# A change to a kernel

A Trainium2 kernel in Tile. Each change is traced through the code before it is run; then its result is given, and at the end why.

## The inputs

From the reference program:

~~~python
D_MODEL = 1024
BATCH = 1
SEQ = 1024
DEPTH = 2
DEC_BATCH = 8
DEC_SEQ = 4
PAST_LEN = 4096
PAGE_SIZE = 128
N_AB = (DEPTH + 1) // 2
N_C = DEPTH // 2
GLA_HEADS = 4
GLA_DK = 64
GLA_DV = 128
GLA_RANK = 16
GLA_TAU = 16.0
GLA_CHUNK = 64
MLA_HEADS = 8
MLA_Q_LORA = 256
MLA_KV_LORA = 256
MLA_NOPE = 64
MLA_ROPE = 32
MLA_V = 64
MLA_SCALE = (MLA_NOPE + MLA_ROPE) ** -0.5
ROPE_THETA = 10000.0
Q_BLOCK = 128
CONV_W = 31
D_FF = 4 * D_MODEL
EPS = 1e-6
GLA_QK_W = GLA_HEADS * GLA_DK
GLA_V_W = GLA_HEADS * GLA_DV
MLA_OUT_W = MLA_HEADS * MLA_V
D_MIX_OUT = GLA_V_W + MLA_OUT_W
SPLIT_POINTS = (GLA_QK_W,
                2 * GLA_QK_W,
                2 * GLA_QK_W + GLA_V_W,
                2 * GLA_QK_W + GLA_V_W + GLA_RANK,
                2 * GLA_QK_W + 2 * GLA_V_W + GLA_RANK,
                2 * GLA_QK_W + 2 * GLA_V_W + GLA_RANK + MLA_Q_LORA)
D_IN = SPLIT_POINTS[-1] + MLA_KV_LORA + MLA_ROPE
kernel_name = 'hybrid_gla_mla_conformer_decode_step'
~~~

The reference program's inputs, by name, type and shape:

~~~text
x_prompt: float32 [1, 1024, 1024]
x_sample: float32 [8, 4, 1024]
cache_kv: float32 [1, 320, 128, 256]
cache_kr: float32 [1, 320, 128, 32]
state_gla: float32 [1, 8, 4, 64, 128]
state_conv: float32 [1, 8, 30, 1024]
page_table: int32 [8, 32]
norm_mix: float32 [2, 1024]
norm_mlp: float32 [2, 1024]
norm_final: float32 [1024]
w_in: float32 [1, 1024, 2096]
w_gate_a2: float32 [1, 16, 256]
b_gate_a: float32 [1, 256]
gla_norm: float32 [1, 128]
mla_q_norm: float32 [1, 256]
mla_kv_norm: float32 [1, 256]
w_uq: float32 [1, 256, 768]
w_ukv: float32 [1, 256, 1024]
w_out_ab: float32 [1, 1024, 1024]
w_pw1: float32 [1, 1024, 2048]
b_pw1: float32 [1, 2048]
w_dw: float32 [1, 31, 1024]
b_dw: float32 [1, 1024]
conv_ln_g: float32 [1, 1024]
conv_ln_b: float32 [1, 1024]
w_pw2: float32 [1, 1024, 1024]
b_pw2: float32 [1, 1024]
w_up: float32 [2, 1024, 4096]
w_down: float32 [2, 4096, 1024]
~~~

## The kernel

This version passes the check below. Parts that the changes do not touch are left out, as marked.

~~~python
import numpy as np
from contextlib import ExitStack
import concourse.bass as bass
import concourse.tile as tile
from concourse import mybir
F32 = mybir.dt.float32
F32R = mybir.dt.float32r
BF = mybir.dt.bfloat16
I32 = mybir.dt.int32
AF = mybir.ActivationFunctionType
OP = mybir.AluOpType
AX = mybir.AxisListType
D = 1024
KD = D // 128
SEQ = 1024
NB = 8
TS = 4
NS = NB * TS
T = SEQ + NS
CH = 352
NCH = T // CH
# ... lines 22 to 31 left out
CW = 31
# ... lines 33 to 38 left out
def consts():
# ... lines 40 to 57 left out
    pos = np.concatenate([np.arange(SEQ), PAST + np.tile(np.arange(TS), NB)]).astype(np.float32)
    inv = np.power(np.float32(10000.0), -np.arange(0, ROPE, 2, dtype=np.float32) / np.float32(ROPE))
    ang = pos[:, None] * inv[None, :].astype(np.float32)
    ang = np.concatenate([ang, ang], axis=-1).T
    r = np.ones((128, T), np.float32)
# ... lines 63 to 65 left out
UNITS = ([("akr",)] + [("in", 128, c) for c in (0, 128, 256, 384)] + [("in", 256, c, i) for c in (512, 768) for i in range(2)] +
         [("in", 128, c) for c in range(1040, 2064, 128)] + [("out", 128, c) for c in range(0, D, 128)] +
         [("up%d" % l, 128, c) for l in range(2) for c in range(0, DFF, 128)] +
         [("down%d" % l, 256, c, b) for l in range(2) for b in range(8) for c in range(0, D, 256)] +
         [("p1", 128, c) for c in range(0, 2 * D, 128)] + [("p2", 128, c) for c in range(0, D, 128)])
UNIT = {u: i for i, u in enumerate(UNITS)}
def layout(inputs):
# ... lines 73 to 85 left out
    d["w_ukT"] = d["w_uk"].T
# ... lines 87 to 91 left out
    for l in range(2):
        src["up%d" % l], src["down%d" % l] = inputs["w_up"][l], inputs["w_down"][l]
# ... lines 94 to 102 left out
OUTS = {"y": (128, KD, T), "kv": (128, 2, T), "kr": (ROPE, T), "gla_prompt": (1, 1, 4, 64, 128),
        "gla_sample": (1, 8, 4, 64, 128), "conv_prompt": (128, KD, CW - 1), "conv_sample": (128, KD, NB, CW - 1)}
def result(o):
# ... lines 106 to 108 left out
    y, kv, kr = rows(o["y"]), rows(o["kv"]), np.ascontiguousarray(o["kr"].T)
    return (y[NS:].reshape(1, SEQ, D), y[:NS].reshape(NB, TS, D), kv[:SEQ].reshape(1, 1, SEQ, LAT),
            kr[:SEQ].reshape(1, 1, SEQ, ROPE), o["gla_prompt"], rows(o["conv_prompt"]).reshape(1, 1, CW - 1, D),
            kv[SEQ:].reshape(1, NB, TS, LAT), kr[SEQ:].reshape(1, NB, TS, ROPE), o["gla_sample"],
            rows(o["conv_sample"]).reshape(1, NB, CW - 1, D))
def program(tc, A):
    with ExitStack() as ctx:
        _program(ctx, tc, A)
def _program(ctx, tc, A):
# ... lines 118 to 137 left out
    sb = ctx.enter_context(tc.tile_pool(name="sb", bufs=1))
# ... lines 139 to 143 left out
    def TY(cols=1, n="y"):
        return sb.tile([128, cols], F32, name=nm(n), tag="y", bufs=24)
# ... lines 146 to 156 left out
                setattr(self, tag, tagged(p, tag, *size) if size else p)
            for tag, (bufs, banks) in psum.items():
                setattr(self, tag, tagged(q, tag, bufs, 512 * banks))
        def close(self):
            self.cm.close()
    def mm(o, l, r, start=True, stop=True):
        pe.matmul(o, lhsT=l, rhs=r, start=start, stop=stop)
    def f(ap):
        return ap.bitcast(F32)
    flip = [0]
    def evac(out, in_):
        flip[0] ^= 1
        if flip[0]:
            act.copy(out, in_)
        else:
            dve.tensor_copy(out, in_)
    ident = sb.tile([128, 128], F32, name="ident")
    ones = sb.tile([128, 128], F32, name="ones")
    dve.memset(ones, 1.0)
    act.copy(TY(), ones[:, 0:1])
    par = sb.tile([128, P_DW], F32, name="par")
    parh = sb.tile([128, P_DW], F32, name="parh")
    sp.dma_start(par, A["par"][:, :P_DW])
    def tr(out, in_, k=128, p0=0):
        pe.transpose(out, in_, ident[p0:p0 + k, p0:p0 + k])
    toks = [(i * 128, 128) for i in range(8)] + [(SEQ, NS)]
    chunks = [(c * CH, CH) for c in range(NCH)]
    ABC = (0, 1, 2)
    def cs_(c):
        return slice(c * CH, c * CH + CH)
    def rsqrt_ops(ss, div, np_, n, tmp, res=None):
        h, t = (tmp(n, n="rs")[:np_, :n] for _ in range(2))
        y = (res or tmp)(n, n="ry")[:np_, :n]
        yield y
        yield dve.tensor_scalar(h, ss, 1.0 / div, EPS, op0=OP.mult, op1=OP.add)
        yield dve.tensor_scalar(t.bitcast(I32), h.bitcast(I32), 1, None, op0=OP.logical_shift_right)
        yield dve.tensor_scalar(y.bitcast(I32), t.bitcast(I32), -1.0, float(0x5f3759df), op0=OP.mult, op1=OP.add)
        yield dve.tensor_scalar(h, h, -0.5, None, op0=OP.mult)
        for _ in range(3):
            yield dve.tensor_tensor(t, y, y, OP.mult)
            yield dve.tensor_tensor(t, t, h, OP.mult)
            yield dve.scalar_tensor_tensor(y, t, 1.5, y, op0=OP.add, op1=OP.mult)
    def rsqrt(*a):
        return list(rsqrt_ops(*a))[0]
    def pinned(o, l, r, start=True, stop=True):
        tc.keep_in_program_order(pe.matmul(o, lhsT=l, rhs=r, start=start, stop=stop))
    def spread(y, n, ps, prod=mm):
        w, hb = n // 4, 512 if prod is pinned else n // 2
        p = ps()
        for g in range(4):
            o = hb * (g // 2) + w * (g % 2)
            prod(p[:, o:o + w], ident[:, 32 * g:32 * g + 1].to_broadcast([128, 128]), y)
        return p
    def rstd(x, n, div, tmp, ps, prod=mm, res=None):
        w = n // 4
        p = ps()
        for g in range(4):
            prod(p[32 * g:32 * g + 32, :w], ones[:, :32], x[:, g * w:g * w + w])
        return spread(rsqrt(p[:, :w], div, 128, w, tmp, res), n, ps, prod)
    class Weights:
        def __init__(self):
# ... lines 218 to 223 stand in the diff
            return range(i, i + len(us))
        def load(self, upto):
            while self.ir < min(upto, len(self.units)):
                r = self.tile(1024, n="wr")
                sp.dma_start(r, A["w"][UNIT[self.units[self.ir]]])
                if self.units[self.ir] == ("akr",):
                    v = r.rearrange("p (k m) -> p k m", m=128)[:, :, 96:112]
                    dve.tensor_scalar(v, v, -1.0, None, op0=OP.mult)
                self.raw[self.ir] = r
                self.ir += 1
        def split(self, upto):
            self.load(upto)
# ... lines 236 to 254 stand in the diff
        for i, k in enumerate(ks):
            for j, (a, b) in enumerate(((0, 0), (1, 0), (0, 1))):
                mm(out, wsel(a, k), xs[b][k][:, c0:c0 + n],
                   start=i == 0 and j == 0, stop=i == len(ks) - 1 and j == 2)
    def wsel(hl, w=128, off=0):
        return lambda part, k: hl[part][:, k * w + off:k * w + off + 128]
    gmix = [par[:, P_MIX + 8 * l:P_MIX + 8 * l + 8] for l in range(2)]
    gmlp = [par[:, P_MLP + 8 * l:P_MLP + 8 * l + 8] for l in range(2)]
    BGQ, credit = [], [0.0]
    def pump(us):
        credit[0] += us
        while BGQ and BGQ[0][0] <= credit[0]:
            cost, fn = BGQ.pop(0)
            credit[0] -= cost
            if callable(fn):
                pinned_(fn)()
        if not BGQ:
            credit[0] = 0.0
    def flush(c):
        if c in [x[1] for x in BGQ]:
            while BGQ[0][1] is not c:
                fn = BGQ.pop(0)[1]
                if callable(fn):
                    pinned_(fn)()
            BGQ.pop(0)
    chains, done, busy = {}, {}, dict(pe=0.0, dve=0.0, act=0.0, pool=0.0)
    def stage(chain, name, fn, subs, deps=()):
        chains.setdefault(chain, []).append((name, fn, subs, deps))
    def emit_next(wait):
        best = None
        for c, q in chains.items():
            if q and all(d in done for d in q[0][3]):
                ready = max([0.0] + [done[d] for d in q[0][3]])
                if wait or ready <= busy["pe"] + (PE_SLACK if q[0][2][0][0] == "pe" else OTHER_SLACK):
                    if best is None or ready < best[0]:
                        best = ready, c
        if best is None:
            return False
        t, c = best
        name, fn, subs, _ = chains[c].pop(0)
        for e, cost in subs:
            if e in busy:
                busy[e] = t = max(t, busy[e]) + cost
                t += 0.15
            else:
                t += cost
        done[name] = t
        pinned_(fn)()
        return True
    def beat(pe_us, **other):
        busy["pe"] += pe_us
        for e, us in other.items():
            busy[e] = max(busy[e], busy["pe"]) + us
        while emit_next(False):
            pass
    def finish(names):
        while any(n not in done for n in names):
            if not emit_next(True):
                raise ValueError
            busy["pe"] = max(busy["pe"], min(busy["pe"] + 1.0, max(done.values())))
    keep_cm = ExitStack()
    keep = keep_cm.enter_context(tc.tile_pool(name="keep", bufs=1, reuse_waits="tile"))
    TK = tagged(keep, "k", 7, T)
# ... lines 318 to 321 left out
    idx = keep.tile([128, NB, NU], I32, name="idx")
    identb, maskb = keep.tile([128, 128], BF, name="identb"), keep.tile([128, 128], BF, name="maskb")
    kr = keep.tile([128, T], F32, name="kr")
    cnew = keep.tile([128, LAT], F32, name="cnew")
    ph = Phase("A", dict(T=(30, T), vs=(2, 256), s=(5, CH), rs=(2, 3 * CH // 4), ry=(3, CH // 4), yl=(1, 3 * CH // 4), E=(2, 832), rq=(2, 1152), ek=(2, 256),
                         ak=(2, 384), jk=(2, 128), S=(2, 128), ss=(2, 16), acc=(3, CH), sb=()), dict(b=(2, 1), g=(6, 1)))
    TT, SM, PS, PG = ph.T, ph.s, ph.b, ph.g
    W.tile = TT
    R = ph.sb.tile([128, T], F32, name="R")
    lvf = ph.sb.tile([128, O_NM - O_LV], F32, name="lvf")
    lvm = lvf.bitcast(I32)
    vbm = bcst[:, O_VB - O_NM:O_VB - O_NM + NB]
    rtok = ph.sb.tile([128, 9], F32, name="rtok")
    def tables():
        mkf, pt = SM(128, n="mkf"), SM(NB * NPG, I32, n="pt")
        nc.scalar.dma_start(mkf, A["const"][:, O_MM:O_MM + 128])
        nc.scalar.dma_start(pt, A["page_table"].rearrange("b u -> (b u)")[None, :].to_broadcast([128, NB * NPG]))
        pool.tensor_copy(identb, ident)
        pool.tensor_copy(maskb, mkf)
        for s in range(4):
            r = slice(32 * s, 32 * s + 32)
            dve.tensor_scalar(idx[r], pt[r].rearrange("p (b u s) -> p b u s", b=NB, s=4)[:, :, :, s], 32.0,
                              iota[r], op0=OP.mult, op1=OP.add)
    st = {}
    IT = 1.0 / 16.0
    X = [[TT(T, F32R, n="xh") for k in range(KD)], [TT(T, F32R, n="xl") for k in range(KD)]]
    raw = {}
    def load_x(c):
        raw[c] = []
        for k0, n in ((0, 3), (3, 3), (6, 2)):
            r = TT(n="xr")
            sp.dma_start(r[:, :n * CH].rearrange("p (k t) -> p k t", k=n), A["x"][:, k0:k0 + n, cs_(c)])
            raw[c] += [r[:, i * CH:i * CH + CH] for i in range(n)]
    def prep(c, *beside):
# ... lines 356 to 358 left out
        for k in range(KD):
            hi, lo, g = X[0][k][:, cs_(c)], X[1][k][:, cs_(c)], gmix[0][:, k:k + 1]
            x = raw[c][k]
            act.activation(hi, x, AF.Copy, scale=g)
            dve.scalar_tensor_tensor(lo, x, g, f(hi), op0=OP.mult, op1=OP.subtract)
# ... lines 364 to 372 left out
        raw.pop(c)
    def factor(c):
        p, w = st.pop(("ss", c)), CH // 4
        ops = rsqrt_ops(p[:, :w], float(D), 128, w, ph.rs, ph.ry)
        y = next(ops)
        yield from ops
        yield act.copy(R[:, cs_(c)], spread(y, CH, PG)[:, :CH])
# ... lines 380 to 385 left out
    def unit(us, ev, **other):
        hl = []
        def chunk(c):
            c0, n = chunks[c]
            p = PS()
            prod(p[:, :n], wsel(hl[0]), X, c0, n)
            ev(p[:, :n], c0, n, c)
            beat(24 * 0.15, **(other or dict(dve=0.45)))
        return [(us if c == 0 else [], lambda *h, c=c: (hl.extend(h), chunk(c))) for c in ABC]
# ... lines 395 to 406 left out
    def gate_setup():
        w2 = st["w2"] = ph.E(256, n="w2")
        pool.memset(w2, 0.0)
        nc.gpsimd.dma_start(w2[:16], A["w_gate_a2"][0])
# ... lines 411 to 413 left out
        pool.memset(rst[:, SEQ:].rearrange("p (c w) -> p c w", w=TS)[:, :, 0:1], 0.0)
    def gate_log():
# ... lines 416 to 418 left out
        for j in range(2):
            bias = par[:, P_BG + j:P_BG + j + 1]
            for c0, n in chunks:
                p = PS()
                mm(p[:, :n], w2[:, 128 * j:128 * j + 128], akr[:, c0:c0 + n])
                dve.tensor_scalar(xa[j][:, c0:c0 + n], p[:, :n], bias, 0.0, op0=OP.add, op1=OP.min)
                act.activation(la[j][:, c0:c0 + n], p[:, :n], AF.Abs, bias=bias)
        for j in range(2):
            act.activation(la[j], la[j], AF.Exp, scale=-1.0)
        for j in range(2):
            act.activation(la[j], la[j], AF.Ln, bias=ones[:, 0:1])
            dve.tensor_tensor(la[j], xa[j], la[j], OP.subtract)
            dve.tensor_tensor_scan(st["B"][j], rst, la[j], 0.0, op0=OP.mult, op1=OP.add)
    def do_kr():
        akr = st.pop("akr")
        rp = TT(n="rope")
        sp.dma_start(rp[64:128], A["rope"][64:128])
        pool.tensor_tensor(akr[64:128], akr[64:128], rp[64:128], OP.mult)
        for c0, n in chunks:
            p = PS()
            mm(p[:, :n], sel, akr[:, c0:c0 + n])
            act.copy(kr[:, c0:c0 + n], p[:, :n])
# ... lines 441 to 449 left out
    def do_v(j):
        hls = []
        def row(i):
# ... lines 453 to 457 left out
            for k in range(KD):
                w = hls[k // 4]
                for x, (a, b) in enumerate(((0, 0), (1, 0), (0, 1))):
                    mm(p[:n, :256], X[a][k][:, t0:t0 + n], w[b][:, (k % 4) * 256:(k % 4) * 256 + 256],
                       start=k == 0 and x == 0, stop=k == KD - 1 and x == 2)
            act.activation(v[i // 4][:n, (i % 4) * 256:(i % 4) * 256 + 256], p[:n, :256], AF.Copy, scale=rtok[:n, i:i + 1])
            beat(24 * 0.11, act=0.3)
        us = [("in", 256, 512 + 256 * j, i) for i in range(2)]
        return [(us if i == 0 else [], lambda *h, i=i: (hls.extend(h), row(i))) for i in range(9)]
    def vrow(i, j, h, n=128):
        return st["v", j][i // 4][:n, (i % 4) * 256 + h * 128:(i % 4) * 256 + h * 128 + 128]
    def do_lat(name, j):
        if j == 0:
            st[name, "acc"], st["cz" if name == "c" else "Q"] = {}, [] if name == "c" else [[], []]
        def ev(p, c0, n, c):
            if c == 0:
                if name == "c":
                    st["cz"].append(TK(n="cz"))
                else:
                    for part in range(2):
                        st["Q"][part].append(TK(T, F32R, n="q"))
            z = st["cz"][j][:, c0:c0 + n] if name == "c" else SM(n="z")
            dve.tensor_tensor(z, p, R[:, c0:c0 + n], OP.mult)
            if name == "q":
                hi, lo = (st["Q"][part][j][:, c0:c0 + n] for part in range(2))
                act.copy(hi, z)
                dve.tensor_tensor(lo, z, f(hi), OP.subtract)
# ... lines 485 to 487 left out
            else:
                a, s = st[name, "acc"][c], SM(n="sq")
                act.activation(s, z, AF.Square)
                pool.tensor_tensor(a, a, s, OP.add)
        return unit(w1((1808 if name == "c" else 1552) + 128 * j), ev, **(dict(dve=0.45, act=0.4) if name == "c" else dict(dve=0.9, act=0.8)))
    def do_g(h):
        def ev(p, c0, n, c):
# ... lines 495 to 497 left out
            act.activation(th, s, AF.Tanh, scale=0.5)
            dve.scalar_tensor_tensor(g[:, c0:c0 + n], th, 1.0, s, op0=OP.add, op1=OP.mult)
# ... lines 500 to 504 left out
    def level_exp(B, n, nl, e):
        o, offs = 0, []
        for ls in GRP:
# ... lines 508 to 511 left out
            for l in ls:
# ... lines 513 to 516 left out
                if l == 0:
                    pool.tensor_tensor(e[:, o:o + n // 2].rearrange("p (b w) -> p b w", w=1), br, ref, OP.subtract)
                    o += n // 2
                else:
                    el, er = halves(e[:, o:o + n], hb)
                    pool.tensor_tensor(el, ref, bl, OP.subtract)
                    pool.tensor_tensor(er, br, ref, OP.subtract)
                    o += n
            act.activation(e[:, o0:o], e[:, o0:o], AF.Exp, scale=IT)
# ... lines 526 to 543 left out
    def gla_item(j, i):
        cs = slice(128 * i, 128 * i + 128)
        z = {}
        def exps():
# ... lines 548 to 553 left out
            pool.tensor_tensor(kd, B[:, 127:128].to_broadcast([128, 128]), B, OP.subtract)
            act.activation(eb, B, AF.Exp, scale=IT)
            act.activation(kd, kd, AF.Exp, scale=IT)
            z["e"] = level_exp(B, 128, 7, ph.E(n="e"))
            pool.tensor_tensor(kd, kd, kk, OP.mult)
        def scale():
# ... lines 560 to 563 left out
            for h, r in enumerate(HR):
                pool.memset(dq[HR[1 - h], h, :], 0.0)
                act.copy(dq[r, h, :], qq[r])
# ... lines 567 to 577 left out
        def masks():
# ... lines 579 to 581 left out
            act.copy(ak[:, 256:384], b3[:, 128:256])
# ... lines 583 to 600 left out
        def state():
# ... lines 602 to 605 left out
            if i:
                dve.scalar_tensor_tensor(sn, st["S", j], ek[:, 127:128], su, op0=OP.mult, op1=OP.add)
# ... lines 608 to 611 left out
            act.copy(o, z.pop("o")[:, :256])
# ... lines 613 to 615 left out
            if i == 7:
                sp.dma_start(A["gla_prompt"][0, 0, 2 * j:2 * j + 2].rearrange("h d v -> (h d) v"), sn)
        return dict(exps=exps, scale=scale, scores=scores, masks=masks, outs=outs, state=state)
    def gla_norm(j, half):
# ... lines 620 to 622 left out
        def scale(i):
            def go():
                for h in range(2):
                    o = st["ot", j][half][:, 256 * i + 128 * h:256 * i + 128 * h + 128]
                    act.activation(o, o, AF.Copy, scale=z["r"][:, 2 * i + h:2 * i + h + 1])
# ... lines 628 to 636 left out
        return root, [scale(i) for i in range(4)], back(0), back(1)
    def gla_sample(j):
        b4 = lambda y: y.rearrange("p (b t) -> p b t", t=TS)
        v2 = lambda y: y.rearrange("p (b v) -> p b v", b=2)
        sin, sout = A["state_gla"][0], A["gla_sample"][0]
        z = {}
        def exps():
            B, kk, qq = (y[:, SEQ:T] for y in (st["B"][j], st["k", j], st["q", j]))
# ... lines 645 to 647 left out
            qe = sx[:, 128:192].rearrange("p (b h t) -> p b h t", b=NB, h=2)
            dq = two(sx[:, 64:128])
            pool.memset(sx[:, 64:192], 0.0)
            act.activation(e, B, AF.Exp, scale=IT)
            pool.tensor_tensor(b4(kd), b4(B)[:, :, 3:4].to_broadcast([128, NB, TS]), b4(B), OP.subtract)
            act.activation(kd, kd, AF.Exp, scale=IT)
            z["e"] = level_exp(B, 32, 2, sx[:, 192:256])
            for h, r in enumerate(HR):
                act.copy(dq[r, h, :], qq[r])
# ... lines 657 to 659 left out
            for h, r in enumerate(HR):
                sp.dma_start(z["s0"][r].rearrange("p (b v) -> p b v", b=NB), sin[:, 2 * j + h].rearrange("b d v -> d b v"))
            z["ebl"] = TY(NB, n="ebl")
            dve.tensor_copy(z["ebl"][:, :, None], b4(e)[:, :, 3:4])
        def scores():
            kk = st["k", j][:, SEQ:T]
# ... lines 666 to 672 left out
        def masks():
# ... lines 674 to 676 left out
            act.copy(ak[:32, 64:192], b1[:32, 256:384])
# ... lines 678 to 684 left out
        def states(b0):
            def go():
                s0 = z["s0"][:, 128 * b0:128 * b0 + 256]
                qe = z["sx"][:, 128:192].rearrange("p (b h t) -> p b h t", b=NB, h=2)
# ... lines 689 to 691 left out
                for b in (b0, b0 + 1):
                    mm(oo[:, :, TS * b:TS * b + TS], v2(s0)[:, b - b0], qe[:, b])
# ... lines 694 to 699 left out
                dve.tensor_tensor(s0, s0, p[:, :256], OP.add)
                if b0 == NB - 2:
                    for h, r in enumerate(HR):
                        nc.gpsimd.dma_start(sout[:, 2 * j + h].rearrange("b d v -> d b v"),
                                            z["s0"][r].rearrange("p (b v) -> p b v", b=NB))
            return go
        def outs():
# ... lines 707 to 711 left out
            act.copy(o, oo)
            dve.tensor_tensor(o, o, oi, OP.add)
            sq = z.pop("sx")[:, 192:256]
            act.activation(sq, o, AF.Square)
            r = rstd(sq, 64, 128.0, ph.rs, PG, res=ph.ry)
            dve.scalar_tensor_tensor(o, o, parh[:, P_GN:P_GN + 1], r[:, :64], op0=OP.mult, op1=OP.mult)
        def gate():
            o = two(z.pop("o"))
            for h in range(2):
                g = st["g", 2 * j + h][:, SEQ:T]
                dve.tensor_tensor(g, g, o[:, h, :], OP.mult)
        return exps, scores, masks, [states(b0) for b0 in range(0, NB, 2)], outs, gate
    def lat_norm(name):
        z, w = {}, CH // 4
        def root():
            acc = st.pop((name, "acc"))
            p = PG()
            if name == "q":
                st["tabq"] = TK(n="tabq")
                sp.dma_start(st["tabq"], A["rope"])
# ... lines 732 to 734 left out
            z["y"] = rsqrt(p[:, :3 * w], float(LAT), 128, 3 * w, ph.rs, ph.yl)
# ... lines 736 to 747 left out
    def lat_out():
        for j in range(2):
            sp.dma_start(A["kv"][:, j, :], st["cz"][j])
        sp.dma_start(A["kr"], kr[64:96])
        p = PS()
        for j in range(2):
            tr(p[:NS, j * 128:j * 128 + 128], st["cz"][j][:, SEQ:T])
        act.copy(cnew[:NS], p[:NS, :LAT])
    mix_dram = dram.tile([128, KD, T], F32, name="mix_dram")
# ... lines 757 to 760 left out
    def gla(j):
        for i in range(8):
# ... lines 763 to 765 left out
            stage("scale", ("scale", n), it["scale"], [("act", 0.4), ("dve", 2.8), ("lag", 0.3)], [("exps", n)] + at("outs", 2))
            stage("scores", ("scores", n), it["scores"], [("pe", 2.3)], [("scale", n)] + at("masks", 1) + at("state", 2))
# ... lines 768 to 779 left out
        for half in range(2):
            root, scale, *back = gla_norm(j, half)
            stage("n", ("nroot", j, half), root, [("dve", 1.5), ("lag", 4.0)], [("state", 8 * j + 3 + 4 * half)])
            for i in range(4):
                stage("n", ("nscale", j, half, i), scale[i], [("act", 0.6)], [("nroot", j, half)])
# ... lines 785 to 797 left out
    for t, o, n in ((ident, O_ID, 128), (sel, O_SEL, 128), (lvf, O_LV, O_NM - O_LV)):
        nc.scalar.dma_start(t, A["const"][:, o:o + n])
    nc.scalar.dma_start(bcst, A["const"][:, O_NM:])
# ... lines 801 to 805 left out
    steps = [([("akr",)], hold.append, 0), side(lambda: load_x(0)), side(lambda: W.load(3)), side(lambda: load_x(1)),
             side(lambda: load_x(2)), side(gate_setup), prep_(0), side(lambda: W.split(2)),
# ... lines 808 to 816 left out
    steps += do_v(0) + [side(do_kr), mark("go", 0)] + do_k(1) + do_q(1) + do_v(1) + [mark("go", 1)]
    for h in range(2):
        steps += do_g(h) + [mark("g", h)]
    steps += [side(lambda: finish([("out", 0, h) for h in range(2)] + [("exps", 7)]))] + do_g(2) + [mark("g", 2)]
    for x in "cq":
        steps += do_lat(x, 0) + do_lat(x, 1) + [mark("lat", x)]
    steps += do_g(3) + [mark("g", 3)]
    steps += [side(lambda: finish([x[0] for q in chains.values() for x in q]))]
    W.after = lambda: busy.update(act=max(busy["act"], busy["pe"]) + 0.95, dve=max(busy["dve"], busy["pe"]) + 1.13)
    run(steps, 1, 1)
    W.after = lambda: None
    cz, Q, tabq = st["cz"], st["Q"], st["tabq"]
    ph.close()
    w_uq = A["w_uq"][0]
    ph = Phase("B", dict(c=(4, T), k0=(4, SEQ), w=(1, 1152), wr=(1, 1536), s=(2, CH), q=(4, T), k1=(4, SEQ), om=(2, 256),
                         P=(1, SEQ), p=(1, 512), PT=(2, SEQ), pT=(2, 512), kr=(2, 512), V=(4, SEQ), sb=(), kv=(8, 1024),
                         sP=(2, 512), O=(3, LAT), cT=(6, 512)), dict(sc=(2, 2), b=(4, 1)))
    SM, PS = ph.s, ph.b
    NU = 8
    kv_src = A["cache_kv"][0].rearrange("n (r j) c -> (n r) (j c)", j=4)
    kr_src = A["cache_kr"].rearrange("n d j r -> (n d) (j r)")
# ... lines 838 to 853 left out
    def prep_wq(hp, wq_=wq_, wp=wp, wqs=wqs):
# ... lines 855 to 863 left out
        act.copy(wqs[0], wp)
        dve.tensor_tensor(wqs[1], wp, f(wqs[0]), OP.subtract)
    def prep_uk(hp):
        sp.dma_start(ukr.rearrange("p (k m) -> p k m", k=2),
                          A["w_uk"].rearrange("(k p) m -> p k m", p=128)[:, :, 128 * hp:128 * hp + 128])
        act.copy(uk[0], ukr)
        dve.tensor_tensor(uk[1], ukr, f(uk[0]), OP.subtract)
# ... lines 871 to 874 left out
    def proj_q(h, c):
        def go():
# ... lines 877 to 879 left out
            hi, lo = (z[:, c0:c0 + n] for z in QT[h])
            dve.tensor_tensor(s, p[:, :n], tabq[:, c0:c0 + n], OP.mult)
            act.copy(hi, s)
            dve.tensor_tensor(lo, s, f(hi), OP.subtract)
        return go
    QT = [[ph.q(T, F32R, n="q") for _ in range(2)] for h in range(2)]
    VM = [ph.V(n="vm") for _ in range(4)]
    C = [[ph.c(T, F32R, n="c") for _ in range(2)] for part in range(2)]
    cs = [ph.sb.tile([128, NS], F32, name=f"cs{j}") for j in range(2)]
    ks = ph.sb.tile([128, NS], F32, name="ks")
    KK = {0: [[ph.k0(SEQ, F32R, n="kk") for _ in range(2)] for h in range(2)]}
    uv = [], []
    def head():
        prep_wq(0)
        prep_uk(0)
        pool.tensor_copy(ks, kr[:, SEQ:T])
        for j in range(2):
            pool.tensor_copy(cs[j], cz[j][:, SEQ:T])
        for x in range(8):
            gather(x)
        for j in range(2):
            act.copy(C[0][j], cz[j])
            dve.tensor_tensor(C[1][j], cz[j], f(C[0][j]), OP.subtract)
        for k in range(2):
            r = ph.cT(n="uvr")
            sp.dma_start(r, A["w_uv"][128 * k:128 * k + 128])
            for part in range(2):
                uv[part].append(ph.cT(512, F32R, n="uv"))
            act.copy(uv[0][k], r)
            dve.tensor_tensor(uv[1][k], r, f(uv[0][k]), OP.subtract)
        kh, kl = KK[0][0]
        act.copy(kh[64:128], kr[64:128, :SEQ])
        dve.tensor_tensor(kl[64:128], kr[64:128, :SEQ], f(kh[64:128]), OP.subtract)
# ... lines 913 to 920 left out
    def proj_k(hp, c0):
        def go():
            p = PS()
            prod(p, lambda part, k: uk[part][:, 128 * k:128 * k + 128], C, c0, 512, range(2))
            for h in range(2):
                hi, lo = (z[0:64, c0:c0 + 512] for z in KK[hp % 2][h])
                act.copy(hi, p[64 * h:64 * h + 64])
                dve.tensor_tensor(lo, p[64 * h:64 * h + 64], f(hi), OP.subtract)
# ... lines 929 to 939 left out
    def score(hp, i, h):
        def go():
# ... lines 942 to 954 left out
            dve.tensor_reduce(nmx, sv, AX.XY if len(wid) > 1 else AX.X, OP.max, negate=True)
# ... lines 956 to 972 left out
    def values(hp, i):
        def go():
# ... lines 975 to 984 left out
            (dve.tensor_copy if (hp, i) == (3, 7) else act.copy)(OM[x][:, (i % 2) * 128:(i % 2) * 128 + 128], p[:, :128])
# ... lines 986 to 989 left out
    qpe = cz[0][:, :SEQ].rearrange("p (j b m) -> p j b m", j=4, b=NB)
    qpn = cz[1][:, 512:768].rearrange("p (b m) -> p b m", b=NB)
    qlat = cz[1][:, :512].rearrange("p (k b m) -> p k b m", k=2, b=NB)
# ... lines 993 to 999 left out
    def samp_q(hp):
        def go():
            for h in range(2):
                p = qproj(h, SEQ, NS, WS.pop(hp) if h else WS[hp])
                dve.tensor_tensor(qs[:, 2 * hp + h, :], p[:, :NS], tabq[:, SEQ:T], OP.mult)
        return go
    def samp_lat():
# ... lines 1007 to 1010 left out
        pv = p[:, :HM * NS].rearrange("p (h b t) -> p b h t", h=HM, b=NB)
# ... lines 1012 to 1014 left out
        act.copy(qpn[64:96].rearrange("p b (h t) -> p b h t", h=HM), pv[64:96])
# ... lines 1016 to 1018 left out
        for h in range(2):
            act.copy(qn[64 * h:64 * h + 64, :, h, :], qs4[0:64, :, h, :])
        wkT = ph.P(n="wkT").rearrange("p (x c) -> p x c", x=4)
        sp.dma_start(wkT, A["w_ukT"].rearrange("(x p) c -> p x c", p=128))
        for k in range(2):
# ... lines 1024 to 1026 left out
            evac(qlat[:, k].rearrange("p b (h t) -> p b h t", h=HM),
                 p[:, :256].rearrange("p (h b t) -> p b h t", h=HM, b=NB))
    def soft(g, sc, n):
        mx, l = TY(n="mx"), TY(n="l")
        dve.tensor_reduce(mx, sc, AX.X, OP.max, negate=True)
        al = None
        if M[g] is not None:
            al, old = TY(n="al"), M[g]
            dve.tensor_tensor(mx, mx, old, OP.min)
            dve.tensor_tensor(al, mx, old, OP.subtract)
# ... lines 1037 to 1040 left out
        if L[g] is not None:
            dve.scalar_tensor_tensor(l, L[g], al, l, op0=OP.mult, op1=OP.add)
        L[g] = l
        return pt, al
    def accum(g, p, al):
# ... lines 1046 to 1048 left out
        else:
            dve.scalar_tensor_tensor(o, O[g], al, p[:, :LAT], op0=OP.mult, op1=OP.add)
        O[g] = o
    def samp_new(g):
        z = {}
        def scores():
# ... lines 1055 to 1062 left out
            dve.tensor_tensor(s, p[:, :NS], newmask[:, 32 * g:32 * g + 32], OP.add)
            z["pt"], z["al"] = soft(g, s, NS)
        def turn():
# ... lines 1066 to 1068 left out
            act.copy(z["tt"][:NS], p[:NS, :128])
# ... lines 1070 to 1076 left out
    def samp_tr(n, k, bi):
        def go():
            kvt = KVT[4 * n + bi]
            CT[n, k, bi] = ct = ph.cT(n="cT")
# ... lines 1081 to 1083 left out
            evac(ct, p)
# ... lines 1085 to 1125 left out
    def samp_end(g):
# ... lines 1127 to 1131 left out
        if g == 0:
            OL.append(ph.sP(n="ol").rearrange("p (k b m) -> p k b m", k=2, b=NB))
        evac(OL[0][:, :, 4 * g:4 * g + 4, :], p[:, :256].rearrange("p (k b m) -> p k b m", k=2, b=4))
    OL = []
    def samp_out():
        uvs = []
        for k in range(2):
            uvs.append(ph.cT(n="uvs"))
            sp.dma_start(uvs[k], A["w_uv"][128 * k:128 * k + 128])
        om = ph.O(128, n="oms")
        for hp in range(4):
            p = PS()
            for k in range(2):
                for h in range(2):
                    hh = 2 * hp + h
                    mm(p[64 * h:64 * h + 64, :NS].rearrange("p (b t) -> p b t", b=NB), uvs[k][:, 64 * hh:64 * hh + 64],
                       OL[0][:, k].rearrange("p b (h t) -> p h b t", h=HM)[:, hh], start=k == 0, stop=k == 1)
            act.copy(om[:, NS * hp:NS * hp + NS], p[:, :NS])
# ... lines 1150 to 1159 left out
    at = {x: n for n, x in enumerate(main)}
    for n, (hp, i, h) in enumerate(main):
        like = [m for m in range(n) if (main[m][1] > 3) == (i > 3)]
        deps = [(("S", n - 2), 0.6 + 0.2 * (main[n - 2][1] + 1))] if n > 1 else [("lat", 1.0)]
        deps += [(("T", m), 0.0) for m in like[-1:]]
# ... lines 1165 to 1168 left out
        deps += [(("T", m), lat(i) - 0.8) for m in like[-1:]] + [(("V", *main[m][:2]), 0.0) for m in like[-2:-1]]
        piece("T", ("T", n), 0.11 * (i + 1), trans(hp, i, h), deps, (i + 4) // 4)
        if h:
            piece("V", ("V", hp, i), 0.27 * (i + 1), values(hp, i), [(("T", n), 1.0)], 1, 0.6)
# ... lines 1173 to 1183 left out
    piece("s0", "lat", 1.0, samp_lat, [(("sq", 3), 0.7)], 3)
    z = [samp_new(0), samp_new(1)]
    for x, l in enumerate((3.0, 2.0, 1.0)):
        for g in range(2):
            piece("s0", ("new", x, g), 0.3, z[g][x], [(("new", x - 1, g) if x else "lat", l)], 1)
    NS_ = len(order)
    for n in range(NS_):
        for k in range(2):
            for b in (0, 2):
                deps = []
                if n:
                    deps.append((("sc", n - 1, k), 0.0) if b == 0 else (("sc", n - 1 + k, 1 - k), 0.0))
                if n > 1:
                    deps.append((("val", n - 2), GLAT))
                else:
                    deps = [(("sc", 0, 0), 0.0)] if k and b else []
                def go(n=n, k=k, b=b):
                    samp_tr(n, k, b)()
                    samp_tr(n, k, b + 1)()
                piece("c", ("tr", n, k, b), 0.88, go, deps, 2)
            piece("c", ("sc", n, k), 0.9 + 1.0 * k, samp_score(n, k),
                  [(("tr", n, k, 2), 1.1), (("new", 0, n % 2), 0.0) if k else ("lat", 1.5)], 0 if k else 1, 6.0)
        piece("v", ("turn", n), 0.44, samp_turn(n), [(("sc", n, 1), 2.6), (("new", 2, n % 2), 0.0)], 1)
        piece("v", ("val", n), 0.9, samp_val(n), [(("turn", n), 1.1)], 1, 0.6)
    for g in range(2):
        piece("v", ("end", g), 0.22, lambda g=g: samp_end(g), [(("val", NS_ - 2 + g), 1.2)], 1)
    piece("v", "out", 1.0, samp_out, [(("end", 1), 1.0)], 4, 0.5)
    after = {"lat": second_keys, ("sq", 1): lambda: samp_prep(3)}
    for hp in range(3):
        after["q", hp, 1, 1] = lambda hp=hp: (prep_wq(hp + 1), prep_uk(hp + 1))
    samp_prep(1)
    samp_prep(2)
    total = {c: sum(x[1] for x in q) for c, q in chains.items()}
    left = dict(total)
    rank = {"q": 0, "s0": 0, "v": 1, "V": 1, "T": 2, "S": 3, "c": 3, "vm": 2}
    t, banks = 0.0, [0.0] * 4
    while any(chains.values()):
        best = None
        for c, q in chains.items():
            if not q:
                continue
            name, cost, fn, deps, nb, hold = q[0]
            if any(d not in end for d, _ in deps):
                continue
            ready = max([t] + [end[d] + l for d, l in deps] + (sorted(banks)[nb - 1:nb] if nb else []))
            key = (max(ready - t, 0.0) > SLACK and ready, rank[c], -(left[c] / total[c] * (1.0 - EARLY) + EARLY) if c == 'c' else -left[c] / total[c])
            if best is None or key < best[0]:
                best = key, c, ready
        _, c, ready = best
        name, cost, fn, deps, nb, hold = chains[c].pop(0)
        left[c] -= cost
        t = ready + cost
        end[name] = t
        banks = sorted(banks)
        banks[:nb] = [t + hold] * nb
        pinned_(fn, (nc.tensor,))()
        if name in after:
            after[name]()
    ph.close()
    keep_cm.close()
    W0 = 528
# ... lines 1245 to 1252 stand in the diff
        return slice(OFF[c], OFF[c] + WID[c])
    def SMC(c, **kw):
        return SM(**kw)[:, :WID[c]]
    def h2(ap):
        return ap.rearrange("p (h n) -> p h n", h=2)
    def pv(p, c):
        return h2(p)[:, :, :WID[c] // 2]
    W.tile = ph.W
    wdw = ph.sb.tile([128, KD, CW], F32, name="wdw")
    xT = [ph.x(n="x") for k in range(KD)]
    XN, RT = {}, {}
    def split_x(src, m, c):
        if m == 0:
            XN[c] = [[], []]
        hi, lo = (ph.X(GW, F32R, n="x" + n)[:, :WID[c]] for n in "hl")
        act.copy(hi, src)
        dve.tensor_tensor(lo, src, f(hi), OP.subtract)
        XN[c][0].append(hi)
        XN[c][1].append(lo)
    NC_ = CW - 1
    u_dram = dram.tile([128, KD, NC_ + T], F32, name="u_dram")
    class Norm:
        def __init__(self, gain):
            self.gain, self.acc = gain, {}
        def square(self, m, c):
            if m == 0:
                self.acc[c] = ph.lS(n="acc")[:, :WID[c]]
                act.activation(self.acc[c], xT[m][:, gs(c)], AF.Square)
            else:
                s = SMC(c, n="sq")
                act.activation(s, xT[m][:, gs(c)], AF.Square)
                pool.tensor_tensor(self.acc[c], self.acc[c], s, OP.add)
        def split(self, m, c):
            if m == 0:
                XN[c] = [[], []]
            hi, lo = (ph.X(GW, F32R, n="x" + n)[:, :WID[c]] for n in "hl")
            x, g = xT[m][:, gs(c)], self.gain[:, m:m + 1]
            act.activation(hi, x, AF.Copy, scale=g)
            dve.scalar_tensor_tensor(lo, x, g, f(hi), op0=OP.mult, op1=OP.subtract)
            XN[c][0].append(hi)
            XN[c][1].append(lo)
        def put(self, m, c):
            self.square(m, c)
            self.split(m, c)
        def root(self, c):
            RT[c] = ph.r(n="r")[:, :WID[c]]
            act.copy(h2(RT[c]), pv(rstd(self.acc.pop(c), WID[c], float(D), ph.rs, PQ, pinned), c))
        def done(self, c):
            self.root(c)
            for m in range(KD):
                self.split(m, c)
    steps = []
    def step(fn, *us):
        steps.append((list(us), fn))
    def load_mix(c, k, queue):
        def go():
            t = SMC(c, n="mx")
            queue.dma_start(t, mix_dram[:, k, gs(c)])
            split_x(t, k, c)
        return go
# ... lines 1313 to 1323 left out
    def out_proj(m, c):
        def go(hl):
            if c == 0:
                sp.dma_start(xT[m][:, NS:], A["x"][:, m, :SEQ])
                sp.dma_start(xT[m][:, :NS], A["x"][:, m, SEQ:])
            p = dense(hl, XN[c], c)
            x = h2(xT[m][:, gs(c)])
            dve.tensor_tensor(x, x, p, OP.add)
# ... lines 1332 to 1334 left out
    def up(l, b, j, cs):
        def go(hl):
            for c in cs:
                p = dense(hl, XN[c], c)
                ah, al = (ph.a(GW, F32R, n="a" + n)[:, :WID[c]] for n in "hl")
# ... lines 1340 to 1342 left out
                act.copy(ah, s2)
                dve.tensor_tensor(al, s2, f(ah), OP.subtract)
                pump(PE_T * WID[c] * 24)
                AH[l, b, j, c] = (ah, al)
        step(go, ("up%d" % l, 128, b * 512 + j * 128))
    def down(l, b, cs, put=None, done=None):
        def unit(u):
            def go(hl):
                for mi in range(2):
                    m = 2 * u + mi
                    for c in cs:
# ... lines 1354 to 1356 left out
                        dve.tensor_tensor(x, x, p, OP.add)
# ... lines 1358 to 1372 left out
    def conv_item(m, c):
# ... lines 1374 to 1378 left out
        def load():
            st["u"], st["y"] = ph.cu(n="u"), ph.X(n="y")[:, :WID[c]]
            Y[m, c] = st["y"]
            sp.dma_start(st["u"][:, :np_ + NC_], u_dram[:, m, p0:p0 + np_ + NC_])
        def tap(j):
            w, i = wdw[:, m, j:j + 1], st["u"][:, j:j + np_]
            y = st["y"][:, s0:]
            if j == 0:
                act.activation(y, i, AF.Identity, bias=bd, scale=w)
            else:
                dve.scalar_tensor_tensor(y, i, w, y, op0=OP.mult, op1=OP.add)
        def taps(j0):
            for j in range(j0, min(j0 + 2, CW)):
                tap(j)
        def old():
            us = ph.cs(n="us").rearrange("p (b s) -> p b s", b=NB)
            nc.sync.dma_start(us[:, :, :NC_], A["state_conv"][:, m])
            sp.dma_start(us[:, :, NC_:], u_dram[:, m, NC_ + SEQ:].rearrange("p (b t) -> p b t", b=NB))
            for h in range(2):
                b0 = NB // 2 * h
                win = ph.cw(n="win").rearrange("p (b t j) -> p b t j", b=NB // 2, t=TS)
                uw = bass.AP(tensor=us.tensor, offset=us.offset + b0 * (NC_ + TS),
                             ap=[list(us.ap[0]), [NC_ + TS, NB // 2], [1, TS], [1, CW]])
                dve.tensor_tensor(win, uw, wdw[:, m, None, None, :].to_broadcast([128, NB // 2, TS, CW]), OP.mult)
                yv = st["y"][:, b0 * TS:b0 * TS + NS // 2]
                dve.tensor_reduce(yv.rearrange("p (b t) -> p b t", t=TS), win, AX.X, OP.add)
            dve.tensor_scalar(st["y"][:, :NS], st["y"][:, :NS], bd, None, op0=OP.add)
        def total():
            y = st["y"]
            if m == 0:
                LNS[c] = ph.lS(n="lsum")[:, :WID[c]]
                act.copy(LNS[c], y)
            else:
                dve.tensor_tensor(LNS[c], LNS[c], y, OP.add)
        q = [(CONV_T[c], lambda j=j: taps(j)) for j in range(0, CW, 2)]
# ... lines 1414 to 1416 left out
        return load, q
    def conv_norm(c):
        st = {}
        def mean():
# ... lines 1421 to 1424 left out
            st["mean"] = ph.ct(n="mean")[:, :WID[c]]
            act.activation(h2(st["mean"]), pv(p, c), AF.Copy, scale=1.0 / D)
        def centre(m):
            y = Y[m, c]
            dve.tensor_tensor(y, y, st["mean"], OP.subtract)
            if m == 0:
                act.activation(LNS[c], y, AF.Square)
            else:
                s = ph.ct(n="sq")[:, :WID[c]]
                act.activation(s, y, AF.Square)
                dve.tensor_tensor(LNS[c], LNS[c], s, OP.add)
        def root():
            st["q"] = ph.ct(n="q")[:, :WID[c]]
            act.copy(h2(st["q"]), pv(rstd(LNS[c], WID[c], float(D), ph.rs, PQ, pinned), c))
        def swish(m):
            y, o, th = Y.pop((m, c)), ph.ct(n="o")[:, :WID[c]], ph.ct(n="th")[:, :WID[c]]
            dve.scalar_tensor_tensor(o, y, par[:, P_LG + m:P_LG + m + 1], st["q"], op0=OP.mult, op1=OP.mult)
            act.activation(th, o, AF.Tanh, bias=parh[:, P_LB + m:P_LB + m + 1], scale=0.5)
            act.activation(o, o, AF.Identity, bias=parh[:, P_LB + m:P_LB + m + 1], scale=0.5)
            dve.scalar_tensor_tensor(o, th, 1.0, o, op0=OP.add, op1=OP.mult)
# ... lines 1445 to 1447 left out
    def conv_queue(c):
        items = [conv_item(m, c) for m in range(KD)]
        q = []
        for m, (load, body) in enumerate(items):
            if m == 0:
                q.append((0.0, load))
# ... lines 1454 to 1459 left out
    def pw1(m, cs):
        def go(hv, hg):
            for c in cs:
# ... lines 1463 to 1466 left out
                act.activation(sv, sv, AF.Identity, bias=parh[:, P_B1 + m:P_B1 + m + 1], scale=0.5)
                act.activation(sg, sg, AF.Tanh, bias=parh[:, P_B1 + 8 + m:P_B1 + 9 + m], scale=0.5)
                dve.scalar_tensor_tensor(u, sg, 1.0, sv, op0=OP.add, op1=OP.mult)
                if c == 0:
                    sp.dma_start(u_dram[:, m, NC_:NC_ + W0 - NS], u[:, NS:])
                    sp.dma_start(u_dram[:, m, NC_ + SEQ:], u[:, :NS])
                    sp.dma_start(A["conv_sample"][:, m, :, NC_ - TS:], u[:, :NS].rearrange("p (b t) -> p b t", b=NB))
                else:
                    sp.dma_start(u_dram[:, m, NC_ + W0 - NS:NC_ + SEQ], u)
                    sp.dma_start(A["conv_prompt"][:, m], u[:, WID[1] - NC_:])
                pump(PE_T * WID[c] * 48)
        step(go, *[("p1", 128, D * h + 128 * m) for h in range(2)])
    def pw2(m, cs):
        def go(hl):
            for c in cs:
                p = dense(hl, XN[c], c)
                x = h2(xT[m][:, gs(c)])
                dve.scalar_tensor_tensor(x, p, par[:, P_B2 + m:P_B2 + m + 1], x, op0=OP.add, op1=OP.add)
# ... lines 1485 to 1489 left out
    def final(c):
        r = pv(rstd(fin.acc.pop(c), WID[c], float(D), ph.rs, PQ, pinned), c)
        for m in range(KD):
            t = SMC(c, n="yo")
            dve.scalar_tensor_tensor(h2(t), h2(xT[m][:, gs(c)]), fin.gain[:, m:m + 1], r, op0=OP.mult, op1=OP.mult)
            sp.dma_start(A["y"][:, m, gs(c)], t)
    LAST = []
    def last_down(h):
# ... lines 1498 to 1501 left out
        def unit(u):
            def go(hl):
                for m in (2 * u, 2 * u + 1):
# ... lines 1505 to 1510 left out
                    dve.tensor_tensor(x, x, p, OP.add)
# ... lines 1512 to 1518 left out
                    if 0 < m < 6:
                        pool.tensor_tensor(z["s"][0], z["s"][0], s, OP.add)
# ... lines 1521 to 1527 left out
        def norm():
# ... lines 1529 to 1532 left out
            r = spread(rsqrt(q[:, :w], float(D), 128, w, ph.rs), n, PQ)[:, :n]
            def scale(m):
# ... lines 1535 to 1538 left out
                if m % 2:
                    sp.dma_start(A["y"][:, m - 1:m + 1, cs], h2(z["t"]))
            for m in range(KD):
                if h:
                    scale(m)
                else:
                    LAST.append(lambda m=m: scale(m))
        for u in range(4):
            step(unit(u), ("down1", 256, 256 * u, 7))
    for k in range(KD):
        step(load_mix(0, k, nc.gpsimd))
    for c in GS_:
        for m in range(KD):
            step(out_proj(m, c), ("out", 128, 128 * m))
            if c == 0:
                step(load_mix(1, m, sp))
        step(lambda c=c: n_mlp0.done(c))
    def ups(l, b, cs, js=range(4)):
        for j in js:
            up(l, b, j, cs)
    def old_rows():
        zz = ph.ct(n="zz")[:, :KD * NC_]
        pool.memset(zz, 0.0)
        sp.dma_start(u_dram[:, :, :NC_], zz.rearrange("p (k s) -> p k s", k=KD))
        sp.dma_start(wdw, A["par"][:, P_DW:].rearrange("p (k j) -> p k j", k=KD))
        for m in range(KD):
            sp.dma_start(A["conv_sample"][:, m, :, 0:NC_ - TS], A["state_conv"][:, m, :, TS:])
    mixed = dict(put=n_mix.put, done=n_mix.root)
    for b in range(8):
        ups(0, b, G0, range(1 if b else 0, 4))
        if b < 7:
            up(0, b + 1, 0, G0)
            down(0, b, G0)
        if b == 4:
            step(pinned_(old_rows, (nc.sync, nc.gpsimd)))
    up(0, 0, 0, G1)
    down(0, 7, G0, **mixed)
    ups(0, 0, G1, range(1, 4))
    for m in range(KD):
        pw1(m, G0)
    step(lambda: conv_queue(0))
    for b in range(8):
        if b:
            ups(0, b, G1, range(1, 4))
        if b < 7:
            up(0, b + 1, 0, G1)
        down(0, b, G1, **(mixed if b == 7 else {}))
    for m in range(7):
        pw1(m, G1)
    step(lambda: flush(0))
    for m in range(KD):
        pw2(m, G0)
    step(lambda: n_mlp1.done(0))
    pw1(7, G1)
    step(lambda: conv_queue(1))
    last = dict(put=fin.square, done=final)
    def mlp1(b0, b1, c):
        for b in range(b0, b1):
            ups(1, b, c, range(0 if b == b0 else 1, 4))
            if b < b1 - 1:
                up(1, b + 1, 0, c)
            if b < 7 or c == G0:
                down(1, b, c, **(last if b == 7 else {}))
    mlp1(0, 7, G0)
    step(lambda: flush(1))
    for m in range(KD):
        pw2(m, G1)
    step(lambda: n_mlp1.done(1))
    mlp1(7, 8, G0)
# ... lines 1608 to 1614 stand in the diff
    from concourse.bass_utils import run_bass_kernel_spmd
    nc = bacc.Bacc("TRN2", target_bir_lowering=False, num_devices=1)
    arrays, A = {}, {}
    for name, a in layout(inputs).items():
        arrays["in_" + name] = a
        A[name] = nc.dram_tensor("in_" + name, a.shape, mybir.dt.from_np(a.dtype), kind="ExternalInput").ap()
    for name, shape in OUTS.items():
        A[name] = nc.dram_tensor("out_" + name, shape, F32, kind="ExternalOutput").ap()
    with tile.TileContext(nc) as tc:
        program(tc, A)
    r = run_bass_kernel_spmd(nc, [arrays], core_ids=[0])
    return result({name: r.results[0]["out_" + name] for name in OUTS})
~~~

## The check

Each version is built for the chip and then run in the instruction-level simulator with its race detector on. The run must end, and the outputs must be finite and agree with the reference within bounds. A version can fail by a data race, a semaphore race, a deadlock, NaN or inf, wrong values, a read of memory that it has not written, or a refusal by the build. The simulator fills memory that was never written with NaN and refuses most reads of bytes that still belong to an earlier tile. Tile gives a tile its slot at its first write; tiles of one tag take their slots in the order in which the code first writes them, while other ready work may be reordered; a deadlock over slots is found when the kernel is built.

## Change 1, to the kernel above

~~~diff
--- before.py
+++ after.py
@@ -218,6 +218,7 @@
             self.units, self.raw, self.hl = [], {}, {}
             self.ir = self.ih = 0
             self.after = lambda: None
+            self.by_dma = lambda i: False
         def add(self, us):
             i = len(self.units)
             self.units += us
@@ -236,19 +237,29 @@
             while self.ih < min(upto, len(self.units)):
                 r = self.raw.pop(self.ih)
                 hi, lo = self.tile(1024, F32R, n="wh"), self.tile(1024, F32R, n="wl")
-                act.copy(hi, r)
-                dve.tensor_tensor(lo, r, f(hi), OP.subtract)
+                if self.by_dma(self.ih):
+                    act.activation(lo, r, AF.Copy, scale=-1.0)
+                    act.copy(hi, r)
+                    nc.gpsimd.dma_start(lo, A["w"][UNIT[self.units[self.ih]]], accum_op=OP.add)
+                else:
+                    act.copy(hi, r)
+                    dve.tensor_tensor(lo, r, f(hi), OP.subtract)
                 self.hl[self.ih] = (hi, lo)
                 self.after()
                 self.ih += 1
     W = Weights()
-    def run(steps, raw=2, ahead=1):
+    def run(steps, raw=2, ahead=1, cap=8):
         ids = [W.add(s[0]) for s in steps]
         for rg, (us, fn, *r) in zip(ids, steps):
             if us:
                 W.split(rg.stop)
-                W.load(rg.stop + (r[0] if r else raw))
-                W.split(rg.stop + (0 if r else ahead))
+                if r:
+                    W.load(rg.stop + r[0])
+                else:
+                    n = max(1, min(ahead, (cap - 2 * len(us) - 1) // 2))
+                    W.load(rg.stop + n)
+                    W.split(rg.stop + n)
+                    W.load(rg.stop + n + max(1, cap - 2 * len(us) - 2 * n))
             fn(*[W.hl.pop(i) for i in rg])
     def prod(out, wsel, xs, c0, n, ks=range(KD)):
         ks = list(ks)
@@ -1245,8 +1256,8 @@
     WID, OFF = (W0, T - W0), (0, W0)
     GW = max(WID)
     ph = Phase("C", dict(a=(11, GW), r=(2, GW), lS=(2, GW), cu=(2, GW + CW - 1), cs=(1, NB * (CW - 1 + TS)),
-                         W=(8, 1024), s=(6, GW), x=(8, T), sb=(), cw=(1, NB // 2 * TS * CW),
-                         rs=(4, GW // 4), ct=(6, GW), X=(32, GW)), dict(b=(3, 2), q=(1, 2)))
+                         W=(9, 1024), s=(6, GW), x=(8, T), sb=(), cw=(1, NB // 2 * TS * CW),
+                         rs=(4, GW // 4), ct=(5, GW), X=(32, GW)), dict(b=(3, 2), q=(1, 2)))
     SM, PS, PQ = ph.s, ph.b, ph.q
     G0, G1, GS_ = (0,), (1,), (0, 1)
     def gs(c):
@@ -1608,7 +1619,11 @@
     mlp1(0, 8, G1)
     last_down(0)
     last_down(1)
-    run(steps, 2, 1)
+    first = len(W.units)
+    def in_mlp(i):
+        return i >= first and W.units[i][0][:2] in ("up", "do")
+    W.by_dma = in_mlp
+    run(steps, 2, 2, 9)
     ph.close()
 def kernel(**inputs):
     import concourse.bacc as bacc
~~~

### Trace

1. The hunks in order.
- Hunk 1: adds `self.by_dma`, false by default.
- Hunk 2a: in `split`, a new branch: ScalarE writes `lo` from `r` with scale -1, ScalarE writes `hi` from `r`, and a GpSimd DMA accumulates the DRAM unit onto `lo`. Tiles `r`, `hi`, `lo`, each 1024 columns, tag of `W.tile`.
- Hunk 2b: `run` gets `cap=8` and a new prefetch rule; it touches tag `T` in phase A and tag `W` in phase C.
- Hunk 3: phase C `W` goes from 8 to 9 slots, `ct` from 6 to 5.
- Hunk 4: `by_dma` is true for phase C units named `up*` or `down*`; the call becomes `run(steps, 2, 2, 9)`.

2. Which units take the new branch. `first = len(W.units)` is read before `run` adds the phase C units, so they have index at least `first`. `"up0"[:2]` is `"up"` and `"down1"[:2]` is `"do"`; `"out"` gives `"ou"`, `"p1"` and `"p2"` match neither. The eight `out` units of each column group use the old branch; the first unit in the new branch is `("up0", 128, 0)`. In phase A the default lambda is in force.

3. Values in the new branch. `act.activation(lo, r, AF.Copy, scale=-1.0)` writes -round(r), where round is the conversion to `F32R`. `act.copy(hi, r)` writes round(r) on the same engine. The DMA adds `A["w"][UNIT[...]]`, the same index that `load` used for `r`. So `lo` becomes w - round(w), the quantity the old `dve.tensor_tensor(lo, r, f(hi), OP.subtract)` formed, up to the rounding of the DMA's own output. Could the sign flip in `load` make `r` differ from DRAM? It applies only to `("akr",)`, which is a phase A unit.

4. Ordering of `lo`. First writer: the activation. Second: the accumulating DMA, which reads and writes `lo`. Readers: the matmuls in `dense` and in `last_down`, through `hl`. The Trainium skill, DMA: Bandwidth & Descriptors, warns that an accumulate loses any write landing between its read and its write. Here `lo` is passed to `dma_start` as a tile operand, so Tile puts the DMA after the activation and the matmuls after the DMA's completion; no other writer of `lo` exists. `r` is read by two consecutive ScalarE instructions that write different tiles, so neither depends on the other's data.

5. Legality of the DMA. The same page ties both accumulate and cast to the GpSimd queue, and says a float32r destination always casts. `lo` is `self.tile(1024, F32R, n="wl")`, the source is the DRAM tensor that `load` copies into an F32 tile over `sp`. The new DMA therefore casts and accumulates at once, and it is issued by `nc.gpsimd`, the queue that allows each. Destination is SBUF, 128 rows of 4096 bytes, each element named once. Whether cast and accumulate may be combined in one DMA, the Trainium skill does not say. This point stays open.

6. Phase C prefetch, `cap` 9, `ahead` 2, one-unit steps. n = max(1, min(2, (9-2-1)//2 = 3)) = 2. The last load goes to `rg.stop + 2 + max(1, 9-2-4 = 3)` = `rg.stop + 5`. First step (unit 0): load r0, split to h0, l0 (r0 then freed); load r1, r2; split: h1, l1 need h0, l0, r1, r2, h1, l1 = 6; h2, l2 need h0, l0, h1, l1, r2, h2, l2 = 7; then r3, r4, r5: 6 + 3 = 9 slots. It fits exactly before `fn` runs.

7. Middle step i. After step i-1's matmuls, live tiles are hi/lo of i and i+1 (4) and raw i+2, i+3, i+4 (3) = 7. Splitting i+2 adds 2 = 9; both readers of `r` are the two ScalarE writes, the DMA reads DRAM and not `r`, so r(i+2) frees, 8. Load of r(i+5) makes 9. Each wait is for a tile whose readers precede it in the code. At the last units `min(upto, len(self.units))` stops loads and the count only falls.

8. Two-unit steps, `pw1`. n = min(2, (9-4-1)//2 = 2) = 2; last load to `rg.stop + 2 + max(1, 9-4-4 = 1)`. Entering from the one-unit step i-1, units i and i+1: live 4 split, raw i+2..i+4, 7. `split(i+2)` is already done. `W.split(i+4)`: unit i+2 peaks at 9, falls to 8 (6 split, raw i+3, i+4). Unit i+3 then needs two more slots: `lo` first takes slot 9, and `hi` needs a tenth while r(i+3) still has a reader pending.

9. Does any tile free at that point? Holders: hi/lo of i and i+1, read by this step's `fn`; hi/lo of i+2; r(i+3); r(i+4); one half of unit i+3. The matmuls of `fn` on units i and i+1 write no `W` tile and need only tiles already written, and Tile may reorder ready work. They run, free hi/lo of unit i, and the waiting write proceeds. Does `fn` need ScalarE behind the blocked write? The slot is given at first write, so the scheduler does not emit the blocked write until a slot is free, and the `act.activation` lines of `pw1` write other tags. The lines of `dense` are left out. In consecutive `pw1` steps the same holds: entering with 4 split and raw i+2, load r(i+3) gives 6, unit i+2 peaks at 8 then 7, unit i+3 peaks at 9 then 8, the load makes 9. Only the entries into `pw1` (at `pw1(0, G0)`, `pw1(0, G1)`, `pw1(7, G1)`) oversubscribe, and there it is a stall rather than a cycle.

10. Phase A, `run(steps, 1, 1)`, `cap` 8. One-unit step: n = 1, raw loads to `rg.stop + 1 + 4`, against `rg.stop + 1` before. Two-unit step: n = 1, loads to `rg.stop + 3`. Up to four more `T` tiles of 30 are held. `X` holds 16, weights up to 8, which leaves 6 for k, q, v, g, `B`, `akr` and the rest. A raw load blocks later first writes of tag `T`, and it frees only at a later split, so a cycle is possible if more than about 6 others are live. Steps that carry a third element take `if r:` and behave as before, since the old `W.split(rg.stop + 0)` did nothing. Which steps carry it is decided in lines left out; the printed first step does, and the printed `unit` and `do_v` tuples do not. The full count cannot be formed.

11. `ct` at 5. `conv_norm` holds `mean` through the `centre` calls, plus `s`; then `q`, with `o` and `th` per `swish`: it needs at most `q`, `o`, `th` at once, 3 of 5. `zz` is freed by its DMA. The tail of `swish` is left out. Space: +4096 bytes for `W`, -2112 (528 × 4) for `ct`, net +1984 per partition; the slot sizes set by `tagged` are left out.

12. Weighing. The printed lines show no certain fault. Possible ones: a slot cycle on `T` in phase A from four more raw tiles (build), refusal of the casting accumulate or of the space (build), then precision of `lo`. The riskiest new access is the accumulate onto `lo`; it is closed by `act.activation(lo, r, AF.Copy, scale=-1.0)` as first writer and by issue on `nc.gpsimd`. The forecast is a narrow pass.

Verdict before the run: it passes the check (chance of passing: 50 in 100).

### Result

The version deadlocked.

~~~text
DeadlockException: Deadlock detected!
Tile wr65_380 (needed by I-381, InstDMACopy from kernel.py::127) is waiting for a slot of tag 'T' of pool 'sAT' (bufs=30); all of that tag's slots are held by a59_368, rst33_183, wh19_154, wh43_252, wh60_370, wl20_155, wl44_253, wl61_371, wr62_374, wr63_376, wr64_378, xh2_129, xh3_130, xh4_131, xh5_132, xh6_133, xh7_134, xh8_135, xh9_136, xl10_137, xl11_138, xl12_139, xl13_140, xl14_141, xl15_142, xl16_143, xl17_144, xr29_174, xr30_176, xr31_178.
Tile b88_581 (needed by I-582, InstMatmult from kernel.py::127) is waiting for a slot of tag 'b' of pool 'pA' (bufs=2); all of that tag's slots are held by b86_529, b87_555.
If the tiles on a line above must be live at the same time, raise bufs= for their tag or give some of them another tag.
  line 1638, in kernel: with tile.TileContext(nc) as tc:
~~~

## Trying a fix

Step 10 found it: wr65_380 is the last of the four raw loads that its `rg.stop + 1 + 4` adds, with wr62_374, wr63_376 and wr64_378 among tag T's 30 holders. b88_581 waits in pool pA. Phase A needs its former prefetch; `cap` then serves phase C alone.

~~~diff
--- before.py
+++ after.py
@@ -249,11 +249,12 @@
                 self.ih += 1
     W = Weights()
-    def run(steps, raw=2, ahead=1, cap=8):
+    def run(steps, raw=2, ahead=1, cap=0):
         ids = [W.add(s[0]) for s in steps]
         for rg, (us, fn, *r) in zip(ids, steps):
             if us:
                 W.split(rg.stop)
-                if r:
-                    W.load(rg.stop + r[0])
+                if r or not cap:
+                    W.load(rg.stop + (r[0] if r else raw))
+                    W.split(rg.stop + (0 if r else ahead))
                 else:
                     n = max(1, min(ahead, (cap - 2 * len(us) - 1) // 2))
~~~

With `cap=0`, `run(steps, 1, 1)` issues the loads and splits of the passing kernel, so phase A's demand on T returns to what it was. Phase C still passes 9 and keeps its prefetch. No slot is added. What the deadlock hid stays open: the casting accumulate onto `lo`, its precision, the entries into `pw1` with nine W slots, and five `ct` slots. Chance of passing: 60 in 100.

The patched version passed the check.

The run confirms that the deadlock came from phase A's added prefetch, and nothing later in the check fails; the patched version was not run on a chip. The patch cures the fault and gives up the deeper prefetch in phase A. "Phase A needs its former prefetch" goes too far: `T` had three slots spare at that point, and a smaller positive `cap` there was not tried.

## Why change 1 failed

Tiles of one tag share its `bufs` and are first written in the order of the code, so a prefetched tile without a slot holds back every later first write of that tag, even one on which the release of a slot depends. Before the change, a one-unit step of phase A without a third element left no raw unit loaded beyond the split, which kept `T` three slots below its limit here. The message also shows both slots of tag `b` in pool `pA` held; the lines that would link their release to a later first write of `T` are left out, so that part of the cycle is inferred.

On a chip. The build stops while the instructions are being ordered, so no program exists and nothing reaches a chip.

The trace in hindsight. Step 10 found the place and the four extra raw tiles, then stopped at "The full count cannot be formed". Its "weights up to 8, which leaves 6" counted only the weights that `cap` bounds: two split pairs and four raw tiles.

The printed `steps` list shows more. `hold.append` likely keeps a split pair past its step, and each `load_x` takes three `TT` tiles. With one such set not yet consumed, 16 for `X`, 8 weights, 2 held and 3 loaded make 29 of 30 before any other tile of the tag. The message adds `rst33_183` and `a59_368`, which makes 31 with the waiting `wr65_380`. Step 12 listed this fault first, but called the accumulate the riskiest access and forecast a pass.

Step 8's "`lo` first takes slot 9" is false for `p1` units, which take the old branch, where `hi` is written first. Step 7's "both readers of `r` are the two ScalarE writes" likewise holds only in the new branch; in the old one VectorE is the second reader, and the count stays the same. The demand for a tenth `W` slot (steps 8 and 9) and the casting accumulate (step 5) both stand in the patched version, which passed the check.

To carry over. When a prefetch helper gains a parameter with an active default, trace that default through every caller that does not pass it. Add the extra tiles to all other live tiles of the shared tag, including held weights and unconsumed input tiles, and compare the sum with `bufs`. A sum above `bufs` is a deadlock only if no holder can be released without the blocked write or a later first write of that tag; otherwise the blocked write only waits.
